# A change to a kernel

A Trainium2 kernel in raw Bass. Each change is traced through the code before it is run; then its result is given, and at the end why.

## The inputs

From the reference program:

~~~python
D_MODEL = 1024
BATCH = 1
SEQ = 512
DEPTH = 2
CHUNK = 64
Q_BLOCK = 128
N_MEM = 256
MAX_STREAM_OFFSET = 4096
LN_EPS = 1e-5
RMS_EPS = 1e-6
DA_HEAD_DIM = 64
DA_V_DIM = 2 * DA_HEAD_DIM
DA_WIDTH = D_MODEL // 2
DA_HEADS = DA_WIDTH // DA_V_DIM
DA_QK = 2 * DA_HEADS * DA_HEAD_DIM
ROPE_THETA = 10000.0
RW_HEAD_DIM = 64
RW_WIDTH = D_MODEL // 4
RW_HEADS = RW_WIDTH // RW_HEAD_DIM
RW_DECAY_RANK = 32
RW_AAA_RANK = 32
RW_GATE_RANK = 64
RW_IN = 3 * RW_WIDTH + RW_DECAY_RANK + RW_AAA_RANK + RW_GATE_RANK
RW_SPLITS = tuple(int(v) for v in np.cumsum([RW_WIDTH, RW_WIDTH, RW_WIDTH, RW_DECAY_RANK, RW_AAA_RANK]))
RW_DECAY_SCALE = math.exp(-0.5)
RW_LNX_EPS = 64e-5
S5_WIDTH = D_MODEL - DA_WIDTH - RW_WIDTH
S5_GROUP_CH = 16
S5_GROUPS = S5_WIDTH // S5_GROUP_CH
S5_STATE = 64
MIX_WIDTH = DA_WIDTH + RW_WIDTH + S5_WIDTH
IN_SIZES = (DA_QK, DA_QK, DA_WIDTH, RW_IN, S5_WIDTH)
IN_WIDTH = sum(IN_SIZES)
IN_SPLITS = tuple(int(v) for v in np.cumsum(IN_SIZES)[:-1])
~~~

The reference program's inputs, by name, type and shape:

~~~text
x: float32 [1, 512, 1024]
mem: float32 [1, 256, 1024]
positions: int32 [1, 512]
w_in: float32 [2, 1024, 2688]
da_lam_q1: float32 [2, 64]
da_lam_k1: float32 [2, 64]
da_lam_q2: float32 [2, 64]
da_lam_k2: float32 [2, 64]
da_subln_g: float32 [2, 128]
rw_mu: float32 [2, 896]
rw_w0: float32 [2, 256]
rw_w2: float32 [2, 32, 256]
rw_a0: float32 [2, 256]
rw_a2: float32 [2, 32, 256]
rw_g2: float32 [2, 64, 256]
rw_k_k: float32 [2, 256]
rw_k_a: float32 [2, 256]
rw_r_k: float32 [2, 4, 64]
rw_lnx_g: float32 [2, 256]
rw_lnx_b: float32 [2, 256]
s5_a_re: float32 [2, 16, 64]
s5_a_im: float32 [2, 16, 64]
s5_b_re: float32 [2, 16, 64, 16]
s5_b_im: float32 [2, 16, 64, 16]
s5_c_re: float32 [2, 16, 16, 64]
s5_c_im: float32 [2, 16, 16, 64]
s5_d: float32 [2, 256]
s5_log_step: float32 [2, 16]
s5_glu_w: float32 [2, 256, 256]
s5_glu_b: float32 [2, 256]
s5_out_g: float32 [2, 256]
w_out: float32 [2, 1024, 1024]
ln1_g: float32 [2, 1024]
ln1_b: float32 [2, 1024]
ca_wq: float32 [2, 1024, 1024]
ca_wkv: float32 [2, 1024, 2048]
ca_wo: float32 [2, 1024, 1024]
ln2_g: float32 [2, 1024]
ln2_b: float32 [2, 1024]
ffn_w_up: float32 [2, 1024, 5632]
ffn_conv_w: float32 [2, 3, 2816]
ffn_conv_b: float32 [2, 2816]
ffn_w_down: float32 [2, 2816, 1024]
ln3_g: float32 [2, 1024]
ln3_b: float32 [2, 1024]
~~~

## The kernel

This version passes the check below. Parts that the changes do not touch are left out, as marked.

~~~python
import math
from contextlib import ExitStack
import numpy as np
import concourse.bass as bass
from concourse import mybir
DEPTH, D, T = 2, 1024, 512
P = 128
KT, NT = D // P, T // P
DA_HEADS, DA_W = 4, 512
RW_W, RW_IN, RW_TILES = 256, 896, 7
S5_W, S5_GROUPS, S5_STATE, S5_CH = 256, 16, 64, 16
S5_TILES = S5_GROUPS * S5_STATE // P
IN_W = 3 * DA_W + RW_IN + S5_W
N_MEM, MT, MEM_HEADS = 256, 2, 4
D_FF = 2816
FT = D_FF // P
CH = 64
# ... lines 18 to 25 left out
TWO_PI_SAFE = 6.283184
# ... lines 27 to 30 left out
C_EYE = 8 * P
C_S5M = C_EYE + CH
# ... lines 33 to 38 left out
C_W = C_SC + len(SC)
LEVELS = [2, 4, 8, 16, 32]
S1 = {}
S2 = {}
# ... lines 43 to 91 left out
def build(nc, io):
# ... lines 93 to 95 left out
    with ctx:
# ... lines 97 to 99 left out
        xT = sb("xT", [P, KT, T])
# ... lines 101 to 103 left out
        ropeC, ropeS = sb("ropeC", [P, T]), sb("ropeS", [P, T])
        K = sb("consts", [P, C_W])
        lev = sb("level_masks", [P, len(LEVELS), 2, P])
        lnrow = sb("lnrow", [P, 2, D])
        col1, col2, col3 = sb("col1", [P, S1_N]), sb("col2", [P, S2_N]), sb("col3", [P, 24])
        stat = sb("stat", [P, 2, 40])
        lamc = sb("lamc", [P, 4])
        s5c = sb("s5c", [P, 24, S5_TILES])
        arena = sb("arena", [P, 24448])
        def view(at, *shape):
            n = int(np.prod(shape))
            assert at + n <= 24448, (at, n)
            v = arena[:, at:at + n]
            if len(shape) == 2:
                v = v.rearrange("p (a b) -> p a b", b=shape[1])
            if len(shape) == 3:
                v = v.rearrange("p (a b c) -> p a b c", b=shape[1], c=shape[2])
            return v
        qT, kT, vtok = view(0, 4, T), view(2048, 4, T), view(4096, NT, DA_W)
        PR = view(6144, RW_TILES, T + 2)
        uT = view(9744, 2, T)
        lrw = view(10768, RW_W)
        bn = view(11024, 2, S5_TILES, S5_CH)
        cn = view(11280, 2, 2, P)
        WK = 11792
        gluw = view(WK, 2, S5_W)
        AP_ = view(WK + 512, 4, T)
        aT = view(WK + 2560, 4, T)
        oh, osq, orr = view(WK + 4608, T), view(WK + 5120, T), view(WK + 5632, T)
# ... lines 133 to 144 stand in the diff
        rP = view(R + 7680, NCH, CH + 1)
        vT_, bT_, kT_ = (view(R + 8200 + 512 * i, NT, P) for i in range(3))
        zA = view(R + 9736, 2, NT * P)
        uw = view(R + 10760, 2, NT * P)
        rZ = view(R + 512 * 7, 2, NT * P)
        rH, rS, rG, rQ = rw["K"], rw["iP"], rw["Bh"], rw["Kh"]
        rY = uT[:, 0, :]
        assert R + 11784 <= 24448
# ... lines 153 to 163 left out
        def const(name):
            i = C_SC + list(SC).index(name)
            return K[:, i:i + 1]
        ident, ones, bones, rot = (K[:, c:c + P] for c in (C_ID, C_ONE, C_BONE, C_ROT))
# ... lines 168 to 173 left out
        S = {}
# ... lines 175 to 192 left out
        def raises(name):
            S[name].n += 1
            return S[name].h, 1
        def latest(name):
            return S[name].h, S[name].n
        def bank(g):
            return banks[groups[g][0]]
        def fills(g):
            return S[f"bank{groups[g][0]}_filled"].h, 1
        def filled(g):
            return S[f"bank{groups[g][0]}_filled"].h, groups[g][1] + 1
        def empties(g):
            return S[f"bank{groups[g][0]}_emptied"].h, 1
        def emptied(g):
            return S[f"bank{groups[g][0]}_emptied"].h, groups[g][1] + 1
        def free_for(g):
            return S[f"bank{groups[g][0]}_emptied"].h, groups[g][1]
        def chan(w, c0, n=256):
            return ("chan", w, c0, n)
# ... lines 212 to 218 stand in the diff
        chunks += [chan("ca_wq", 256 * i) for i in range(4)]
        chunks += [chan("ca_wkv", 256 * i) for i in range(4)]
        chunks += [tok("ca_wkv", 4 * i, 4, D + 512 * h) for h in range(2) for i in range(2)]
        chunks += [tok("ca_wo", 4 * i, 4, 512 * h) for h in range(2) for i in range(2)]
        for i in range(FT // 2):
            chunks += [chan("ffn_w_up", 256 * i), chan("ffn_w_up", D_FF + 256 * i)]
        chunks += [tok("ffn_w_down", 4 * i, min(4, FT - 4 * i), 0) for i in range(6)]
        def slot(c):
            v = ring[:, c % RING, :]
            kind = chunks[c]
# ... lines 229 to 242 left out
            with eng.Fori(0, DEPTH) as l:
                new_segment()
                body(l)
                rest()
        @block.tensor
# ... lines 248 to 257 stand in the diff
                return banks[b]
            mm = nc.tensor.matmul
            def next_chunk():
                c = state["chunk"]
                state["chunk"] += 1
                return c, slot(c)
            def loaded(c):
                return S[f"slot{c % RING}_loaded"].h, 16 * (c // RING + 1)
            def used_with_group(c, g):
                used[c] = filled(g)
            def used_with_step(c):
                one = raises("chunk_used")
                used[c] = latest("chunk_used")
                return one
            def transposes(g, srcs):
                ps = take_bank(g)
                pe.wait_ge(*free_for(g))
                for i, s in enumerate(srcs):
                    ins = nc.tensor.transpose(ps[:, i * P:(i + 1) * P], s, ident)
                ins.then_inc(*fills(g))
            def to_channels(tag, t):
# ... lines 279 to 284 stand in the diff
                    pe.wait_ge(*loaded(c))
                    for j in range(chunks[c][3] // P):
                        g = names.pop(0)
                        ps = take_bank(g)
                        pe.wait_ge(*free_for(g))
# ... lines 290 to 296 stand in the diff
                        g = f"{tag}{t}{h}"
                        ps = take_bank(g)
                        pe.wait_ge(*free_for(g))
                        for k in range(KT):
                            ins = mm(ps[:, :], lhs[:, k, t * P:(t + 1) * P], weights(h, k), start=k == 0, stop=k == KT - 1)
                        ins.then_inc(*fills(g))
                return g
            def four_chunks(tag, lhs):
                cs = [next_chunk() for _ in range(4)]
                for c, _ in cs:
                    pe.wait_ge(*loaded(c))
                g = project_tokens_resident(tag, lhs, lambda h, k: cs[2 * h + k // 4][1][:, k % 4, :])
                for c, _ in cs:
                    used_with_group(c, g)
            def prologue():
                fresh()
                pe.wait_ge(S["small_loaded"].h, 16 * 6)
# ... lines 314 to 346 stand in the diff
                    pe.wait_ge(*free_for(f"glu{n}"))
# ... lines 348 to 359 stand in the diff
                    h, i = todo[n]
                    for s in range(2):
                        g = f"sc{h}{i}{s}"
                        ps = take_bank(g)
                        pe.wait_ge(*free_for(g))
                        r = slice(64 * s, 64 * s + 64)
                        mm(ps[:, 0:(i + 1) * P], qT[r, h, i * P:(i + 1) * P], kT[r, h, 0:(i + 1) * P], start=True, stop=False)
                        ins = mm(ps[:, i * P + 64:(i + 1) * P], K[0:1, C_MROW:C_MROW + P], K[0:1, C_NEG:C_NEG + CH],
                                 start=False, stop=True)
                        ins.then_inc(*fills(g))
                def weights(n):
# ... lines 371 to 373 left out
                    if i == NT - 1:
# ... lines 375 to 377 left out
                        pe.wait_ge(*free_for(f"o{h}"))
                        for b in range(NT):
                            ins = mm(ps[:, b * P:T], vtok[:, b, h * P:(h + 1) * P], aT[:, b, b * P:T], start=b == 0, stop=b == NT - 1)
                        ins.then_inc(*fills(f"o{h}"))
                def norm(h):
                    pe.wait_ge(*emptied(f"o{h}"))
                    ps = take_bank(f"oss{h}")
                    pe.wait_ge(*free_for(f"oss{h}"))
                    mm(ps[:, :], ones, osq, start=True, stop=True).then_inc(*fills(f"oss{h}"))
# ... lines 387 to 539 left out
            def cross():
# ... lines 541 to 549 left out
                def weights(n):
# ... lines 551 to 553 left out
                    if i == NT - 1:
                        for ii in range(NT):
                            pe.wait_ge(*emptied(f"pT{h}{ii}"))
                        for d in range(2):
                            g = f"co{h}{d}"
                            ps = take_bank(g)
                            pe.wait_ge(*free_for(g))
                            for m in range(MT):
                                ins = mm(ps[:, :], mV[:, m, (2 * h + d) * P:(2 * h + d + 1) * P], pT2[:, m, :], start=m == 0, stop=m == 1)
                            ins.then_inc(*fills(g))
# ... lines 564 to 568 left out
            def body(l):
# ... lines 570 to 573 left out
                for i, n in enumerate((S1_N, S2_N, 24)):
                    ps = take_bank(f"sheet{i}")
                    pe.wait_ge(*free_for(f"sheet{i}"))
                    nc.tensor.transpose(ps[:, 0:n], sheet[0:n, i, :], ident[0:n, 0:n]).then_inc(*fills(f"sheet{i}"))
                ps = take_bank("cT")
                pe.wait_ge(*free_for("cT"))
                for i in range(2):
                    for ct in range(2):
                        ins = nc.tensor.transpose(ps[:, (2 * i + ct) * P:(2 * i + ct + 1) * P], cn[:, i, ct, :], ident)
                ins.then_inc(*fills("cT"))
                pe.wait_ge(S["lam_row"].h, 1)
                ps = take_bank("lam")
                pe.wait_ge(*free_for("lam"))
                mm(ps[:, 0:2], ones[0:1, :], lamr[0:1, 4, 0:2], start=True, stop=True).then_inc(*fills("lam"))
                for t in range(NT):
                    for h in range(2):
# ... lines 590 to 625 stand in the diff
                attention()
                for j in range(2):
                    rwkv(j)
                pe.wait_ge(S["hT_s5"].h, 2)
# ... lines 630 to 640 left out
                for h in range(2):
                    vs = [take_bank(f"mv{m}{h}") for m in range(MT)]
                    for m in range(MT):
                        pe.wait_ge(*free_for(f"mv{m}{h}"))
                    for half in range(2):
                        c, w = next_chunk()
                        pe.wait_ge(*loaded(c))
                        for m in range(MT):
                            for k in range(4):
                                kk = 4 * half + k
                                ins = mm(vs[m][:, :], memT[:, kk, m * P:(m + 1) * P], w[:, k, :], start=kk == 0, stop=kk == KT - 1)
                            if half:
                                ins.then_inc(*fills(f"mv{m}{h}"))
# ... lines 654 to 683 left out
                for i in range(6):
                    c, w = next_chunk()
                    pe.wait_ge(*loaded(c))
                    for t in range(NT):
                        for k in range(chunks[c][3]):
                            kk = 4 * i + k
# ... lines 690 to 707 left out
        def _(sp):
# ... lines 709 to 727 left out
            with sp.Fori(0, DEPTH) as l:
                new_segment()
                def layer_chunk(c):
                    kind = chunks[c]
# ... lines 732 to 773 left out
        def _(act):
# ... lines 775 to 789 left out
            def body(l):
# ... lines 791 to 795 left out
                def copy_out(g, dst, n=T):
                    act.wait_ge(*filled(g))
                    ps = bank(g)
                    A(dst, ps[:, 0:n], ACT.Copy).then_inc(*empties(g))
                    act.wait_ge(*emptied(g))
                def channels_out(tag, t):
                    for h in range(2):
# ... lines 803 to 805 left out
                        A(xT[:, 4 * h:4 * h + 4, t * P:(t + 1) * P], ps[:, :].rearrange("p (k t) -> p k t", k=4), ACT.Copy).then_inc(*empties(g))
                        act.wait_ge(*emptied(g))
                def layer_norm(n, t):
                    act.wait_ge(S["ln_var"].h, NT * n + t + 1)
                    v = stat[:, t % 2, 1:2]
                    A(v, v, ACT.Ln, bias=const("ln_eps")).then_inc(*raises("act_step"))
                    act.wait_ge(*latest("act_step"))
                    A(v, v, ACT.Exp, scale=-0.5).then_inc(*raises("ln_rstd"))
# ... lines 814 to 821 left out
                A(s5c[:, 0, :], col3[:, 0:8], ACT.Exp).then_inc(*raises("s5_col_a"))
                act.wait_ge(*latest("s5_col_a"))
                act.wait_ge(S["s5_col_v"].h, 2)
                A(s5c[:, 3, :], s5c[:, 1, :], ACT.Exp).then_inc(*raises("s5_col_a"))
                act.wait_ge(*latest("s5_col_a"))
                A(s5c[:, 8, :], s5c[:, 5, :], ACT.Sin).then_inc(*raises("act_step"))
                act.wait_ge(*latest("act_step"))
                A(s5c[:, 9, :], s5c[:, 5, :], ACT.Abs).then_inc(*raises("act_step"))
                act.wait_ge(*latest("act_step"))
                A(s5c[:, 9, :], s5c[:, 9, :], ACT.Sin, bias=const("half_pi"), scale=-1.0).then_inc(*raises("s5_col_a"))
                act.wait_ge(*latest("s5_col_a"))
                act.wait_ge(*filled("cT"))
                ps = bank("cT")
                A(cT[:, 0:2, :], ps[:, 0:2 * P].rearrange("p (a b) -> p a b", a=2), ACT.Copy).then_inc(*raises("act_step"))
# ... lines 836 to 867 stand in the diff
                    A(s_r[:, n, :], ps[:, :], ACT.Sigmoid, bias=col2[:, S2["s5_glu_b"][0] + n:S2["s5_glu_b"][0] + n + 1]).then_inc(*empties(f"glu{n}"))
                    act.wait_ge(*emptied(f"glu{n}"))
# ... lines 870 to 875 stand in the diff
                act.wait_ge(*latest("act_step"))
                A(yT[:, 1, :], yT[:, 0, :], ACT.Exp, scale=-0.5).then_inc(*empties("s5ss"))
                act.wait_ge(*emptied("s5ss"))
                def attn_head_out(h):
# ... lines 880 to 883 left out
                    A(oh, ps[:, :], ACT.Copy).then_inc(*raises("act_step"))
                    act.wait_ge(*latest("act_step"))
                    A(osq, ps[:, :], ACT.Square).then_inc(*empties(f"o{h}"))
                    act.wait_ge(*emptied(f"o{h}"))
                def attn_head_norm(h):
                    act.wait_ge(*filled(f"oss{h}"))
                    ps = bank(f"oss{h}")
                    A(orr, ps[:, :], ACT.Ln, bias=const("rms_eps"), scale=1.0 / P).then_inc(*empties(f"oss{h}"))
                    act.wait_ge(*emptied(f"oss{h}"))
                    A(orr, orr, ACT.Exp, scale=-0.5).then_inc(*raises("attn_rs"))
                    act.wait_ge(*latest("attn_rs"))
                def attn_weights_out(n):
# ... lines 896 to 901 left out
                    A(aT[:, 0:i + 1, i * P:(i + 1) * P], ps[:, 0:(i + 1) * P].rearrange("p (a b) -> p a b", a=i + 1), ACT.Copy).then_inc(*empties(g))
                    act.wait_ge(*emptied(g))
                for n in range(DA_HEADS * NT + 1):
                    h, i = n // NT, n % NT
                    if n < DA_HEADS * NT:
                        for s in range(2):
# ... lines 908 to 913 left out
                            A(AP_[:, 2 * (n % 2) + s, 0:(i + 1) * P], ps[:, 0:(i + 1) * P], ACT.Exp,
                                   bias=stat[:, n % 2, 4 + s:5 + s], scale=0.125, accum_out=stat[:, n % 2, 6 + s:7 + s]).then_inc(*empties(g))
# ... lines 916 to 1065 left out
        def _(dve):
            V = nc.vector
            tt, ts, stt = V.tensor_tensor, V.tensor_scalar, V.scalar_tensor_tensor
            mult, add, sub = ALU.mult, ALU.add, ALU.subtract
# ... lines 1070 to 1085 left out
                V.tensor_copy(posf, posr.bitcast(i32)).then_inc(*raises("dve_step"))
# ... lines 1087 to 1090 left out
            def body(l):
# ... lines 1092 to 1142 left out
                rho, sn, cs = s[3], s[8], s[9]
                tt(s[10], rho, cs, mult).then_inc(*raises("dve_step"))
                dve.wait_ge(*latest("dve_step"))
                ts(s[10], s[10], -1.0, None, add).then_inc(*raises("dve_step"))
# ... lines 1147 to 1153 left out
                tt(s[12], s[12], s[13], add).then_inc(*raises("dve_step"))
                dve.wait_ge(*latest("dve_step"))
                V.reciprocal(s[12], s[12]).then_inc(*raises("dve_step"))
# ... lines 1157 to 1161 left out
                tt(s[13], s[13], s[14], add).then_inc(*raises("dve_step"))
# ... lines 1163 to 1168 left out
                dve.wait_ge(*latest("dve_step"))
                tt(s[14], s[14], s[15], sub).then_inc(*raises("dve_step"))
                dve.wait_ge(*latest("dve_step"))
                tt(s[14], s[14], s[12], mult).then_inc(*raises("dve_step"))
                dve.wait_ge(*latest("dve_step"))
# ... lines 1174 to 1270 stand in the diff
                    tt(zT[:, n, :], zT[:, n, :], s_r[:, n, :], mult).then_inc(*raises("s5_g"))
                    dve.wait_ge(*latest("s5_g"))
                dve.wait_ge(*emptied("s5ss"))
                dve.wait_ge(*filled(f"v{NT - 1}"))
                for ct in range(2):
                    g0 = S2["s5_out_g"][0] + ct
                    stt(hT[:, 6 + ct, :], zT[:, ct, :], col2[:, g0:g0 + 1], yT[:, 1, :], mult, mult).then_inc(*raises("hT_s5"))
                    dve.wait_ge(*latest("hT_s5"))
                def head_out(h):
                    dve.wait_ge(S["attn_rs"].h, h + 1)
                    stt(hT[:, h, :], oh, lamc[:, 2:3], orr, mult, mult).then_inc(*raises("hT_da"))
                    dve.wait_ge(*latest("hT_da"))
                for n in range(DA_HEADS * NT):
# ... lines 1284 to 1286 left out
                    for b in range(2):
                        dve.wait_ge(*filled(f"sc{h}{i}{b}"))
                        ps = bank(f"sc{h}{i}{b}")
                        V.reduce_max(st[:, 8 + b:9 + b], ps[:, 0:w], AX.X).then_inc(*raises("dve_step"))
                        dve.wait_ge(*latest("dve_step"))
                        ts(st[:, 4 + b:5 + b], st[:, 8 + b:9 + b], -0.125, None, mult).then_inc(*raises("attn_max"))
# ... lines 1293 to 1295 left out
                    V.reciprocal(st[:, 6:8], st[:, 6:8]).then_inc(*raises("dve_step"))
# ... lines 1297 to 1325 left out
                        V.tensor_tensor_scan(rP[:, c, 1:], t0[:, c * CH:(c + 1) * CH], zero, 1.0, mult, add).then_inc(*raises("dve_step"))
# ... lines 1327 to 1479 left out
                for i in range(FT):
# ... lines 1481 to 1484 left out
                    ts(fc, a[:, 2:T + 2], w(2), col1[:, 3 * FT + i:3 * FT + i + 1], mult, add).then_inc(*raises("dve_step"))
                    dve.wait_ge(*latest("dve_step"))
                    stt(fc, a[:, 1:T + 1], w(1), fc, mult, add).then_inc(*raises("dve_step"))
                    dve.wait_ge(*latest("dve_step"))
                    stt(fc, a[:, 0:T], w(0), fc, mult, add).then_inc(*raises("ffn_c"))
# ... lines 1490 to 1495 left out
                for t in range(NT):
# ... lines 1497 to 1499 left out
                    stt(xx, xx, ALPHA, ps[:, :], mult, add).then_inc(*empties(f"dn{t}0"))
# ... lines 1501 to 1505 left out
        def _(pool):
            G = nc.gpsimd
            def prologue():
                pass
            def body(l):
# ... lines 1511 to 1529 stand in the diff
                    for t in range(NT):
                        pool.wait_ge(S["ln_hat"].h, NT * n + t + 1)
                        G.tensor_tensor(x[:, t, :], x[:, t, :], lnrow[:, 0, :], ALU.mult).then_inc(*raises("pool_step"))
                        pool.wait_ge(*latest("pool_step"))
                        G.tensor_tensor(x[:, t, :], x[:, t, :], lnrow[:, 1, :], ALU.add).then_inc(*raises("ln_out"))
# ... lines 1535 to 1556 left out
~~~

## The check

Each version is built for the chip and then run in the instruction-level simulator with its race detector on. The run must end, and the outputs must be finite and agree with the reference within bounds. A version can fail by a data race, a semaphore race, a deadlock, NaN or inf, wrong values, a read of memory that it has not written, or a refusal by the build. The simulator fills memory that was never written with NaN and refuses most reads of bytes that still belong to an earlier tile.

## Change 1, to the kernel above

~~~diff
--- before.py
+++ after.py
@@ -133,12 +133,17 @@
         S = WK + 6144
         cT = view(S, 4, P)
         bpad, bT, cpad = view(S + 512, 2, P), view(S + 768, 2, P), view(S + 1024, 2, P)
-        s_c, s_s = view(S + 1280, T), view(S + 1792, T)
+        s_cos = [view(S + 1280, T), view(S + 5376, T)]
+        s_sin = [view(S + 1792, T), view(S + 5888, T)]
         s_m = [view(S + 2304 + 512 * i, T) for i in range(4)]
         s_z = [view(S + 4352 + 512 * i, T) for i in range(2)]
-        s_x = [view(S + 5376 + 512 * i, T) for i in range(2)]
         assert S + 6400 <= 24448
+        s_turn, s_round = view(WK + 512, T), view(WK + 1024, T)
+        rope_a, rope_b = view(WK + 1536, T), view(WK + 2048, T)
+        s_n = [view(WK + 2560 + 512 * i, T) for i in range(4)]
         yT, zT, s_r = view(WK + 4608, 2, T), view(WK + 2560, 2, T), view(WK + 512, 2, T)
+        shifted = view(WK + 5632, T)
+        b_parts = view(WK + 5632, 4, S5_CH)
         R = WK + 512
         rw = {n: view(R + 512 * i, T) for i, n in enumerate(
             ["LR", "a", "g", "t0", "iP", "kk", "kmod", "A", "B", "Bh", "K", "Kh", "R", "bonus", "t1"])}
@@ -212,7 +217,7 @@
         def tok(w, k0, nk, n0):
             return ("tok", w, k0, nk, n0)
         RW0 = 3 * DA_W
-        chunks = [chan("w_in", RW0 + 256 * i) for i in range(4)] + [chan("w_in", RW0 + 1024, 128)]
+        chunks = [chan("w_in", RW0 + RW_IN)] + [chan("w_in", RW0 + 256 * i) for i in range(3)] + [chan("w_in", RW0 + 768, 128)]
         chunks += [chan("w_in", 256 * i) for i in range(4)]
         chunks += [tok("w_in", 4 * i, 4, 2 * DA_W) for i in range(2)]
         chunks += [tok("w_out", 4 * i, 4, 512 * h) for h in range(2) for i in range(2)]
@@ -248,10 +253,14 @@
         def _(pe):
             state = {}
             def fresh():
-                state.update(rot=0, long=0, uses=[0] * 8, chunk=0)
-            def take_bank(g, long=False):
-                b = 6 + state["long"] % 2 if long else state["rot"] % 6
-                state["long" if long else "rot"] += 1
+                state.update(uses=[0] * 8, chunk=0)
+                share_banks(turn=[0, 1, 2, 3, 4, 5, 6, 7])
+            def share_banks(**pools):
+                state["pools"] = pools
+            def take_bank(g, kind="turn"):
+                pool = state["pools"][kind]
+                b = pool.pop(0)
+                pool.append(b)
                 assert g not in groups, g
                 groups[g] = (b, state["uses"][b])
                 state["uses"][b] += 1
@@ -279,6 +288,9 @@
                 for h in range(2):
                     transposes(f"{tag}{t}{h}", [x[:, t, (4 * h + i) * P:(4 * h + i + 1) * P] for i in range(4)])
             def project_channels(names, rhs, n=T):
+                for _ in projection_steps(names, rhs, n):
+                    pass
+            def projection_steps(names, rhs, n=T):
                 names = list(names)
                 while names:
                     c, w = next_chunk()
@@ -290,7 +302,9 @@
                         for k in range(KT):
                             ins = mm(ps[:, 0:n], w[:, k, j * P:(j + 1) * P], rhs[:, k, :], start=k == 0, stop=k == KT - 1)
                         ins.then_inc(*fills(g))
-                    used_with_group(c, g)
+                        if j == chunks[c][3] // P - 1:
+                            used_with_group(c, g)
+                        yield g
             def project_tokens_resident(tag, lhs, weights):
                 for t in range(NT):
                     for h in range(2):
@@ -314,33 +328,33 @@
                 for m in range(MT):
                     for h in range(2):
                         transposes(f"mem{m}{h}", [memtok[:, m, (4 * h + i) * P:(4 * h + i + 1) * P] for i in range(4)])
-            def s5_main(j):
-                ct, jj = j // 4, j % 4
+            def s5_inputs_T(j):
                 pe.wait_ge(S["s5_b"].h, j + 1)
                 ps = take_bank(f"bT{j}")
                 pe.wait_ge(*free_for(f"bT{j}"))
                 for i in range(2):
                     ins = nc.tensor.transpose(ps[:, i * P:(i + 1) * P], bpad[:, i, :], ident)
                 ins.then_inc(*fills(f"bT{j}"))
+            def s5_inputs(j):
                 pe.wait_ge(*emptied(f"bT{j}"))
                 for i in range(2):
-                    ps = take_bank(f"bu{j}{i}")
+                    ps = take_bank(f"bu{j}{i}", "s5_in")
                     pe.wait_ge(*free_for(f"bu{j}{i}"))
-                    mm(ps[:, :], bT[:, i, :], uT[:, ct, :], start=True, stop=True).then_inc(*fills(f"bu{j}{i}"))
+                    mm(ps[:, :], bT[:, i, :], uT[:, j // 4, :], start=True, stop=True).then_inc(*fills(f"bu{j}{i}"))
             def s5_out(j):
                 ct, jj = j // 4, j % 4
                 if jj == 0:
-                    state["y"] = take_bank(f"y{ct}", long=True)
+                    state["y"] = take_bank(f"y{ct}", "s5_y")
                     pe.wait_ge(*free_for(f"y{ct}"))
                 pe.wait_ge(S["s5_x"].h, 2 * (j + 1))
                 pe.wait_ge(S["s5_c"].h, j + 1)
                 for i in range(2):
-                    ins = mm(state["y"][:, :], cpad[:, i, :], s_x[i], start=jj == 0 and i == 0, stop=jj == 3 and i == 1)
+                    ins = mm(state["y"][:, :], cpad[:, i, :], s_n[2 * i], start=jj == 0 and i == 0, stop=jj == 3 and i == 1)
                 if jj == 3:
                     ins.then_inc(*fills(f"y{ct}"))
                 else:
                     ins.then_inc(S["s5_y"].h, 1)
-            def s5_tail():
+            def s5_gate():
                 pe.wait_ge(S["s5_z"].h, 2)
                 for n in range(2):
                     ps = take_bank(f"glu{n}")
@@ -348,12 +362,41 @@
                     for k in range(2):
                         ins = mm(ps[:, :], gluw[:, k, n * P:(n + 1) * P], zT[:, k, :], start=k == 0, stop=k == 1)
                     ins.then_inc(*fills(f"glu{n}"))
+            def s5_norm():
                 pe.wait_ge(S["s5_sq"].h, 1)
                 ps = take_bank("s5ss")
                 pe.wait_ge(*free_for("s5ss"))
                 for k in range(2):
                     ins = mm(ps[:, :], ones, s_r[:, k, :], start=k == 0, stop=k == 1)
                 ins.then_inc(*fills("s5ss"))
+            def mixer_projections():
+                for _ in projection_steps([f"rw{i}" for i in range(RW_TILES)], xT):
+                    yield
+                for i, nm in enumerate(projection_steps([f"q{i}" for i in range(4)] + [f"k{i}" for i in range(4)], xT)):
+                    if i:
+                        rotate(i - 1)
+                    yield
+                cs = [next_chunk() for _ in range(2)]
+                for c, _ in cs:
+                    pe.wait_ge(*loaded(c))
+                for t in range(NT):
+                    g = f"v{t}"
+                    ps = take_bank(g)
+                    pe.wait_ge(*free_for(g))
+                    for k in range(KT):
+                        ins = mm(ps[:, :], xT[:, k, t * P:(t + 1) * P], cs[k // 4][1][:, k % 4, :], start=k == 0, stop=k == KT - 1)
+                    ins.then_inc(*fills(g))
+                    if t == 0:
+                        rotate(7)
+                    if t == NT - 1:
+                        for c, _ in cs:
+                            used_with_group(c, g)
+                    yield
+            def rotate(i):
+                pe.wait_ge(*emptied(f"{'qk'[i // 4]}{i % 4}"))
+                ps = take_bank(f"rot{i}", "rot")
+                pe.wait_ge(*free_for(f"rot{i}"))
+                mm(ps[:, :], rot, (qT if i < 4 else kT)[:, i % 4, :], start=True, stop=True).then_inc(*fills(f"rot{i}"))
             def attention():
                 todo = [(h, i) for h in range(DA_HEADS) for i in range(NT)]
                 def scores(n):
@@ -590,36 +633,30 @@
                         pe.wait_ge(*emptied(f"x0{t}{h}"))
                 for nm in ("sheet0", "sheet1", "sheet2", "lam"):
                     pe.wait_ge(*emptied(nm))
-                project_channels([f"rw{i}" for i in range(RW_TILES)] + ["u0", "u1"], xT)
-                project_channels([f"q{i}" for i in range(4)] + [f"k{i}" for i in range(4)], xT)
-                for i in range(8):
-                    nm = f"{'qk'[i // 4]}{i % 4}"
-                    pe.wait_ge(*emptied(nm))
-                    ps = take_bank(f"rot{i}")
-                    pe.wait_ge(*free_for(f"rot{i}"))
-                    mm(ps[:, :], rot, (qT if i < 4 else kT)[:, i % 4, :], start=True, stop=True).then_inc(*fills(f"rot{i}"))
-                vs = [take_bank(f"v{t}") for t in range(NT)]
-                for t in range(NT):
-                    pe.wait_ge(*free_for(f"v{t}"))
-                for half in range(2):
-                    c, w = next_chunk()
-                    pe.wait_ge(*loaded(c))
-                    for t in range(NT):
-                        for k in range(4):
-                            kk = 4 * half + k
-                            ins = mm(vs[t][:, :], xT[:, kk, t * P:(t + 1) * P], w[:, k, :], start=kk == 0, stop=kk == KT - 1)
-                        if half:
-                            ins.then_inc(*fills(f"v{t}"))
-                    if half:
-                        used_with_group(c, f"v{NT - 1}")
-                    else:
-                        ins.then_inc(*used_with_step(c))
+                share_banks(turn=[0, 1, 2], rot=[3, 7], s5_in=[4, 5], s5_y=[6])
+                project_channels(["u0", "u1"], xT)
+                steps = mixer_projections()
                 pe.wait_ge(*emptied("u0"))
                 pe.wait_ge(*emptied("u1"))
+                s5_inputs_T(0)
+                next(steps)
+                s5_inputs(0)
                 for j in range(S5_TILES):
-                    s5_main(j)
-                    s5_out(j)
-                s5_tail()
+                    next(steps)
+                    if j + 1 < S5_TILES:
+                        s5_inputs_T(j + 1)
+                    if j:
+                        s5_out(j - 1)
+                    next(steps)
+                    if j + 1 < S5_TILES:
+                        s5_inputs(j + 1)
+                s5_out(S5_TILES - 1)
+                next(steps)
+                s5_gate()
+                next(steps)
+                s5_norm()
+                assert next(steps, "done") == "done"
+                share_banks(turn=[0, 1, 2, 3, 4, 5, 6, 7])
                 for t in range(NT):
                     pe.wait_ge(*emptied(f"v{t}"))
                 pe.wait_ge(S["rope_done"].h, 8)
@@ -836,32 +873,43 @@
                 act.wait_ge(*latest("act_step"))
                 A(cT[:, 2:4, :], ps[:, 2 * P:].rearrange("p (a b) -> p a b", a=2), ACT.Copy, scale=-1.0).then_inc(*empties("cT"))
                 act.wait_ge(*emptied("cT"))
-                for i in range(RW_TILES):
-                    copy_out(f"rw{i}", PR[:, i, 2:T + 2])
+                def s5_tables(j):
+                    act.wait_ge(S["s5_tables"].h, j + 1)
+                    if j >= 2:
+                        act.wait_ge(S["s5_n"].h, 4 * (j - 1))
+                    A(s_sin[j % 2], s_turn, ACT.Sin, scale=TWO_PI_SAFE).then_inc(*raises("act_step"))
+                    act.wait_ge(*latest("act_step"))
+                    A(s_round, s_turn, ACT.Abs).then_inc(*raises("act_step"))
+                    act.wait_ge(*latest("act_step"))
+                    A(s_cos[j % 2], s_round, ACT.Sin, bias=const("half_pi"), scale=-TWO_PI_SAFE).then_inc(*raises("s5_col_a"))
+                    act.wait_ge(*latest("s5_col_a"))
+                def s5_inputs_T(j):
+                    act.wait_ge(*filled(f"bT{j}"))
+                    ps = bank(f"bT{j}")
+                    if j:
+                        act.wait_ge(*filled(f"bu{j - 1}1"))
+                    A(bT, ps[:, 0:2 * P].rearrange("p (a b) -> p a b", a=2), ACT.Copy).then_inc(*empties(f"bT{j}"))
+                    act.wait_ge(*emptied(f"bT{j}"))
                 copy_out("u0", uT[:, 0, :])
                 copy_out("u1", uT[:, 1, :])
-                for i in range(8):
-                    copy_out(f"{'qk'[i // 4]}{i % 4}", (qT if i < 4 else kT)[:, i % 4, :])
-                for t in range(NT):
-                    copy_out(f"v{t}", vtok[:, t, :])
+                results = [(f"rw{i}", PR[:, i, 2:T + 2]) for i in range(RW_TILES)]
+                results += [(f"q{i}", qT[:, i, :]) for i in range(4)] + [(f"k{i}", kT[:, i, :]) for i in range(4)]
+                results += [(f"v{t}", vtok[:, t, :]) for t in range(NT)]
+                s5_tables(0)
+                s5_inputs_T(0)
+                copy_out(*results[0])
                 for j in range(S5_TILES):
-                    act.wait_ge(S["s5_tables"].h, j + 1)
-                    if j:
-                        act.wait_ge(S["s5_n"].h, 4 * j)
-                    A(s_s, s_z[0], ACT.Sin, scale=TWO_PI_SAFE).then_inc(*raises("act_step"))
-                    act.wait_ge(*latest("act_step"))
-                    A(s_z[1], s_z[0], ACT.Abs).then_inc(*raises("act_step"))
-                    act.wait_ge(*latest("act_step"))
-                    A(s_c, s_z[1], ACT.Sin, bias=const("half_pi"), scale=-TWO_PI_SAFE).then_inc(*raises("s5_col_a"))
-                    act.wait_ge(*latest("s5_col_a"))
-                    act.wait_ge(*filled(f"bT{j}"))
-                    ps = bank(f"bT{j}")
-                    A(bT, ps[:, 0:2 * P].rearrange("p (a b) -> p a b", a=2), ACT.Copy).then_inc(*empties(f"bT{j}"))
-                    act.wait_ge(*emptied(f"bT{j}"))
+                    copy_out(*results[2 * j + 1])
+                    if j + 1 < S5_TILES:
+                        s5_tables(j + 1)
+                        s5_inputs_T(j + 1)
+                    copy_out(*results[2 * j + 2])
+                act.wait_ge(*filled("y1"))
                 for ct in range(2):
                     act.wait_ge(*emptied(f"y{ct}"))
                     A(zT[:, ct, :], yT[:, ct, :], ACT.Gelu_apprx_tanh).then_inc(*raises("s5_z"))
                     act.wait_ge(*latest("s5_z"))
+                copy_out(*results[-2])
                 for n in range(2):
                     act.wait_ge(*filled(f"glu{n}"))
                     ps = bank(f"glu{n}")
@@ -870,6 +918,7 @@
                 act.wait_ge(S["s5_g"].h, 2)
                 A(s_r, zT, ACT.Square).then_inc(*raises("s5_sq"))
                 act.wait_ge(*latest("s5_sq"))
+                copy_out(*results[-1])
                 act.wait_ge(*filled("s5ss"))
                 ps = bank("s5ss")
                 A(yT[:, 0, :], ps[:, :], ACT.Ln, bias=const("rms_eps"), scale=1.0 / S5_W).then_inc(*raises("act_step"))
@@ -1174,97 +1223,112 @@
                 dve.wait_ge(*emptied("cT"))
                 V.memset(PR[:, :, 0:2], 0.0).then_inc(*raises("dve_step"))
                 dve.wait_ge(*latest("dve_step"))
-                for i in range(RW_TILES):
+                def token_shift(i):
                     dve.wait_ge(*emptied(f"rw{i}"))
-                    tt(s_m[0], PR[:, i, 1:T + 1], PR[:, i, 2:T + 2], sub).then_inc(*raises("dve_step"))
-                    dve.wait_ge(*latest("dve_step"))
-                    stt(PR[:, i, 2:T + 2], s_m[0], col2[:, i:i + 1], PR[:, i, 2:T + 2], mult, add).then_inc(*raises("shift_done"))
+                    tt(shifted, PR[:, i, 1:T + 1], PR[:, i, 2:T + 2], sub).then_inc(*raises("dve_step"))
+                    dve.wait_ge(*latest("dve_step"))
+                    stt(PR[:, i, 2:T + 2], shifted, col2[:, i:i + 1], PR[:, i, 2:T + 2], mult, add).then_inc(*raises("shift_done"))
                     dve.wait_ge(*latest("shift_done"))
-                for i in range(8):
+                def rotary(i):
                     raw = (qT if i < 4 else kT)[:, i % 4, :]
                     dve.wait_ge(*filled(f"rot{i}"))
                     ps = bank(f"rot{i}")
-                    tt(s_m[1], ps[:, :], ropeS[:, :], mult).then_inc(*empties(f"rot{i}"))
+                    tt(rope_a, ps[:, :], ropeS[:, :], mult).then_inc(*empties(f"rot{i}"))
                     dve.wait_ge(*emptied(f"rot{i}"))
-                    tt(s_m[2], raw, ropeC[:, :], mult).then_inc(*raises("dve_step"))
-                    dve.wait_ge(*latest("dve_step"))
-                    tt(raw, s_m[1], s_m[2], add).then_inc(*raises("rope_done"))
+                    tt(rope_b, raw, ropeC[:, :], mult).then_inc(*raises("dve_step"))
+                    dve.wait_ge(*latest("dve_step"))
+                    tt(raw, rope_a, rope_b, add).then_inc(*raises("rope_done"))
                     dve.wait_ge(*latest("rope_done"))
                 iota = K[:, C_IOTA:C_IOTA + T]
-                for j in range(S5_TILES):
-                    ct, jj = j // 4, j % 4
-                    def c(i):
-                        return s5c[:, i, j:j + 1]
-                    mask = K[:, C_S5M + jj * P:C_S5M + (jj + 1) * P]
-                    q, m = s_z[0], s_z[1]
-                    ts(q, iota, c(7), None, mult).then_inc(*raises("dve_step"))
+                def s5_mask(j):
+                    return K[:, C_S5M + j % 4 * P:C_S5M + (j % 4 + 1) * P]
+                def s5_turns(j):
+                    q, m = s_turn, s_round
+                    ts(q, iota, s5c[:, 7, j:j + 1], None, mult).then_inc(*raises("dve_step"))
                     dve.wait_ge(*latest("dve_step"))
                     ts(m, q, ROUND, ROUND, add, sub).then_inc(*raises("dve_step"))
                     dve.wait_ge(*latest("dve_step"))
                     tt(q, q, m, sub).then_inc(*raises("dve_step"))
                     dve.wait_ge(*latest("dve_step"))
-                    stt(q, iota, c(6), q, mult, add).then_inc(*raises("dve_step"))
+                    stt(q, iota, s5c[:, 6, j:j + 1], q, mult, add).then_inc(*raises("dve_step"))
                     dve.wait_ge(*latest("dve_step"))
                     ts(m, q, ROUND, ROUND, add, sub).then_inc(*raises("dve_step"))
                     dve.wait_ge(*latest("dve_step"))
                     tt(q, q, m, sub).then_inc(*raises("s5_tables"))
                     dve.wait_ge(*latest("s5_tables"))
+                def s5_padded_b(j):
+                    gr, gi = s5c[:, 13, j:j + 1], s5c[:, 14, j:j + 1]
+                    br, bi = bn[:, 0, j, :], bn[:, 1, j, :]
+                    ts(b_parts[:, 0, :], bi, gi, None, mult).then_inc(*raises("dve_step"))
+                    dve.wait_ge(*latest("dve_step"))
+                    ts(b_parts[:, 1, :], bi, gr, None, mult).then_inc(*raises("dve_step"))
+                    dve.wait_ge(*latest("dve_step"))
+                    stt(b_parts[:, 2, :], br, gr, b_parts[:, 0, :], mult, sub).then_inc(*raises("dve_step"))
+                    dve.wait_ge(*latest("dve_step"))
+                    stt(b_parts[:, 3, :], br, gi, b_parts[:, 1, :], mult, add).then_inc(*raises("dve_step"))
+                    dve.wait_ge(*latest("dve_step"))
                     if j:
-                        dve.wait_ge(S["s5_x"].h, 2 * j)
-                    br, bi = bn[:, 0, j, :], bn[:, 1, j, :]
-                    b4 = s_m[0][:, 0:64].rearrange("p (a b) -> p a b", b=16)
-                    ts(b4[:, 0, :], bi, c(14), None, mult).then_inc(*raises("dve_step"))
-                    dve.wait_ge(*latest("dve_step"))
-                    ts(b4[:, 1, :], bi, c(13), None, mult).then_inc(*raises("dve_step"))
-                    dve.wait_ge(*latest("dve_step"))
-                    stt(b4[:, 2, :], br, c(13), b4[:, 0, :], mult, sub).then_inc(*raises("dve_step"))
-                    dve.wait_ge(*latest("dve_step"))
-                    stt(b4[:, 3, :], br, c(14), b4[:, 1, :], mult, add).then_inc(*raises("dve_step"))
-                    dve.wait_ge(*latest("dve_step"))
-                    if j:
-                        dve.wait_ge(*emptied(f"bT{j - 1}"))
+                        dve.wait_ge(*filled(f"bT{j - 1}"))
                     for i in range(2):
-                        tt(bpad[:, i, :].rearrange("p (g h) -> p g h", h=16), b4[:, 2 + i, :].unsqueeze(1).to_broadcast([P, 8, 16]),
-                                mask.rearrange("p (g h) -> p g h", h=16), mult).then_inc(*raises("s5_b" if i else "dve_step"))
+                        tt(bpad[:, i, :].rearrange("p (g h) -> p g h", h=16), b_parts[:, 2 + i, :].unsqueeze(1).to_broadcast([P, 8, 16]),
+                                s5_mask(j).rearrange("p (g h) -> p g h", h=16), mult).then_inc(*raises("s5_b" if i else "dve_step"))
                         dve.wait_ge(*latest("s5_b" if i else "dve_step"))
-                    if j:
-                        if jj == 0:
-                            dve.wait_ge(*filled(f"y{ct - 1}"))
-                        else:
-                            dve.wait_ge(S["s5_y"].h, j - ct)
-                    for i in range(2):
-                        tt(cpad[:, i, :], cT[:, 2 * i + ct, :], mask, mult).then_inc(*raises("s5_c" if i else "dve_step"))
-                        dve.wait_ge(*latest("s5_c" if i else "dve_step"))
+                def s5_skip(ct):
+                    dve.wait_ge(*filled(f"y{ct}"))
+                    ps = bank(f"y{ct}")
+                    stt(yT[:, ct, :], uT[:, ct, :], col2[:, S2["s5_d"][0] + ct:S2["s5_d"][0] + ct + 1], ps[:, :], mult, add).then_inc(*empties(f"y{ct}"))
+                    dve.wait_ge(*emptied(f"y{ct}"))
+                s5_turns(0)
+                s5_padded_b(0)
+                for j in range(S5_TILES):
+                    ct = j // 4
+                    cos, sin = s_cos[j % 2], s_sin[j % 2]
                     dve.wait_ge(S["s5_col_a"].h, 4 + j)
                     dve.wait_ge(*filled(f"bu{j}0"))
                     pr = bank(f"bu{j}0")
                     dve.wait_ge(*filled(f"bu{j}1"))
                     pi = bank(f"bu{j}1")
-                    tt(s_m[0], pr[:, :], s_c, mult).then_inc(*raises("dve_step"))
-                    dve.wait_ge(*latest("dve_step"))
-                    tt(s_m[1], pi[:, :], s_s, mult).then_inc(*raises("dve_step"))
-                    dve.wait_ge(*latest("dve_step"))
-                    tt(s_m[2], pi[:, :], s_c, mult).then_inc(*empties(f"bu{j}1"))
+                    tt(s_m[0], pr[:, :], cos, mult).then_inc(*raises("dve_step"))
+                    dve.wait_ge(*latest("dve_step"))
+                    tt(s_m[1], pi[:, :], sin, mult).then_inc(*raises("dve_step"))
+                    dve.wait_ge(*latest("dve_step"))
+                    tt(s_m[2], pi[:, :], cos, mult).then_inc(*empties(f"bu{j}1"))
                     dve.wait_ge(*emptied(f"bu{j}1"))
-                    tt(s_m[3], pr[:, :], s_s, mult).then_inc(*empties(f"bu{j}0"))
+                    tt(s_m[3], pr[:, :], sin, mult).then_inc(*empties(f"bu{j}0"))
                     dve.wait_ge(*emptied(f"bu{j}0"))
+                    if j + 1 < S5_TILES:
+                        s5_turns(j + 1)
+                        s5_padded_b(j + 1)
+                    for i in range(2 * j, min(2 * j + 2, RW_TILES)):
+                        token_shift(i)
+                    if j >= 4:
+                        rotary(2 * j - 8)
+                        if j < 7:
+                            rotary(2 * j - 7)
                     dve.wait_ge(S["s5_w"].h, 2 * j + 2)
                     for i in range(2):
-                        V.tensor_tensor_scan(s_z[i], c(3).to_broadcast([P, T]), s_x[i], 0.0, mult, add).then_inc(*raises("dve_step"))
+                        V.tensor_tensor_scan(s_z[i], s5c[:, 3, j:j + 1].to_broadcast([P, T]), s_m[2 * i], 0.0, mult, add).then_inc(*raises("dve_step"))
                         dve.wait_ge(*latest("dve_step"))
-                    tt(s_m[0], s_z[0], s_c, mult).then_inc(*raises("s5_n"))
+                    if j:
+                        if j % 4 == 0:
+                            dve.wait_ge(*filled(f"y{ct - 1}"))
+                        else:
+                            dve.wait_ge(S["s5_y"].h, j - ct)
+                    tt(s_n[0], s_z[0], cos, mult).then_inc(*raises("s5_n"))
                     dve.wait_ge(*latest("s5_n"))
-                    tt(s_m[1], s_z[1], s_s, mult).then_inc(*raises("s5_n"))
+                    tt(s_n[1], s_z[1], sin, mult).then_inc(*raises("s5_n"))
                     dve.wait_ge(*latest("s5_n"))
-                    tt(s_m[2], s_z[0], s_s, mult).then_inc(*raises("s5_n"))
+                    tt(s_n[2], s_z[0], sin, mult).then_inc(*raises("s5_n"))
                     dve.wait_ge(*latest("s5_n"))
-                    tt(s_m[3], s_z[1], s_c, mult).then_inc(*raises("s5_n"))
+                    tt(s_n[3], s_z[1], cos, mult).then_inc(*raises("s5_n"))
                     dve.wait_ge(*latest("s5_n"))
-                    if jj == 3:
-                        dve.wait_ge(*filled(f"y{ct}"))
-                        ps = bank(f"y{ct}")
-                        stt(yT[:, ct, :], uT[:, ct, :], col2[:, S2["s5_d"][0] + ct:S2["s5_d"][0] + ct + 1], ps[:, :], mult, add).then_inc(*empties(f"y{ct}"))
-                        dve.wait_ge(*emptied(f"y{ct}"))
+                    for i in range(2):
+                        tt(cpad[:, i, :], cT[:, 2 * i + ct, :], s5_mask(j), mult).then_inc(*raises("s5_c" if i else "dve_step"))
+                        dve.wait_ge(*latest("s5_c" if i else "dve_step"))
+                    if j == 4:
+                        s5_skip(0)
+                rotary(7)
+                s5_skip(1)
                 dve.wait_ge(*filled("glu1"))
                 for n in range(2):
                     dve.wait_ge(*emptied(f"glu{n}"))
@@ -1511,19 +1575,14 @@
                 for j in range(S5_TILES):
                     pool.wait_ge(*emptied(f"bu{j}1"))
                     pool.wait_ge(*emptied(f"bu{j}0"))
-                    if j:
-                        if j % 4 == 0:
-                            pool.wait_ge(*filled(f"y{j // 4 - 1}"))
-                        else:
-                            pool.wait_ge(S["s5_y"].h, j - j // 4)
-                    G.tensor_tensor(s_x[0], s_m[0], s_m[1], ALU.add).then_inc(*raises("s5_w"))
+                    G.tensor_tensor(s_m[0], s_m[0], s_m[1], ALU.add).then_inc(*raises("s5_w"))
                     pool.wait_ge(*latest("s5_w"))
-                    G.tensor_tensor(s_x[1], s_m[2], s_m[3], ALU.subtract).then_inc(*raises("s5_w"))
+                    G.tensor_tensor(s_m[2], s_m[2], s_m[3], ALU.subtract).then_inc(*raises("s5_w"))
                     pool.wait_ge(*latest("s5_w"))
                     pool.wait_ge(S["s5_n"].h, 4 * j + 4)
-                    G.tensor_tensor(s_x[0], s_m[0], s_m[1], ALU.subtract).then_inc(*raises("s5_x"))
+                    G.tensor_tensor(s_n[0], s_n[0], s_n[1], ALU.subtract).then_inc(*raises("s5_x"))
                     pool.wait_ge(*latest("s5_x"))
-                    G.tensor_tensor(s_x[1], s_m[2], s_m[3], ALU.add).then_inc(*raises("s5_x"))
+                    G.tensor_tensor(s_n[2], s_n[2], s_n[3], ALU.add).then_inc(*raises("s5_x"))
                     pool.wait_ge(*latest("s5_x"))
                 for n in range(3):
                     pool.wait_ge(S["rows_loaded"].h, 32 * (n + 1))
~~~

### Trace

1. Inventory.
- Views: two `s_cos`/`s_sin` pairs; `s_x` goes; new `s_turn`, `s_round`, `rope_a`, `rope_b`, `s_n`, `shifted`, `b_parts`.
- Chunk list: the u chunk moves first.
- `take_bank`: pools replace the 6+2 rotation.
- `projection_steps` yields per tile.
- PE: S5 is split into `s5_inputs_T`, `s5_inputs`, `s5_out`, `s5_gate`, `s5_norm`; new `mixer_projections`, `rotate` and interleaved body.
- ACT: `s5_tables`, `s5_inputs_T`, `results` interleaved with copies.
- DVE: shift, rotary and S5 steps interleaved.
- Pool: in place on `s_m` and `s_n`, with the `s5_y` wait removed.

2. Space. S = 17936. `s_cos` takes S+1280 and S+5376, `s_sin` S+1792 and S+5888, the last ending at S+6400 = 24336, under 24448 words. `s_m` is S+2304..4352 and `s_z` S+4352..5376. From WK: `s_turn` 512..1024, `s_round` ..1536, `rope_a` ..2048, `rope_b` ..2560, `s_n` 2560..4608, `yT` 4608..5632, `shifted` 5632..6144. Overlaps left: `s_r` on `s_turn`/`s_round`, `zT` on `s_n[0]`, `s_n[1]`, and `b_parts` on `shifted`. The last pair is DVE only, and each use waits on its own step.

3. Chunks. The u chunk covers RW0+896..1152. The rw chunks are 256·3+128 = 896, seven tiles. The total stays five, and `project_channels(["u0","u1"])` uses exactly one. Generator yields are 7+8+4 = 19. Calls of `next` are 1+16+1+1 = 19, and the twentieth returns "done". `used_with_group` runs before the last yield of each chunk, and both v chunks are marked at t = 3.

4. Do ACT copies follow the same order? `results` 0..6 are rw, 7..14 q/k, 15..18 v. PE issues index 0, then 2j+1 and 2j+2 per trip, then 17 and 18. ACT copies the same indices, with `results[-2]` = 17 and `results[-1]` = 18. They agree.

5. Banks. The turn pool gives u0→0, u1→1, bT0→2, rw0→0. Each trip gives 1, bT→2, 0. In trip 7 there is no bT, so v0→1, v1→2, then v2→0, glu0→1, glu1→2, v3→0, s5ss→1. `bu` sits on 4 and 5, `y` on 6, `rot` on 3 and 7. v3 needs v2 emptied, and ACT copies v2 before glu. s5ss needs glu0 emptied, which precedes `s5_sq`. Every take is guarded by `free_for`, with counts per bank that carry over from the earlier eight-way rotation. Fills come only from PE, and a bank's successive empties are separated by a fill, so no wait can be met by a stray increment.

6. Could the first trips deadlock? DVE runs `s5_turns(0)` and `s5_padded_b(0)`, giving `s5_tables` 1 and `s5_b` 1. PE transposes bT0 and issues rw0. ACT does tables(0), bT0 and rw0. PE issues bu0. DVE j=0 waits `s5_col_a` 4, and three printed increments precede tables(0), so that value is met by tables(0). It then makes the products, turns(1), padded_b(1) with `filled(bT0)`, and shifts 0 and 1. The shift of rw1 needs result 1, which ACT copies before it asks for tables(1). PE's bT1 needs `s5_b` 2, raised before those shifts. No cycle.

7. Middle trip, j=4. DVE wants rot0 and rot1. rotate(0) is issued with index 8 in trip 3, rotate(1) with index 9 at the start of trip 4. rotate(1) waits `emptied(q1)`, result 8, copied in ACT's trip 3. rotate(2), with index 10, needs bank 3 back from rotary(0), which runs in DVE's trip 4 before any wait on later PE work. DVE then waits `filled(y0)`; PE's `s5_out(3)` stands before index 10 and needs `s5_x` 8 and `s5_c` 4, both from trip 3. The `s5_inputs_T(5)` ahead of it needs `s5_b` 6, raised before rotary(0). y1 takes bank 6 at `s5_out(4)` in PE trip 5 and needs y0 emptied; `s5_skip(0)` ends DVE trip 4. This runs.

8. Last trip. DVE j=7 does rotary(6), issued with index 14, then waits `s5_y` ≥ 7-1 = 6, which is outputs 0,1,2,4,5,6; out(6) follows index 15 in PE trip 7. rotate(7) follows v0 and needs k3 emptied (result 14) and rot5 emptied in DVE trip 6. After the loop come rotary(7) and `s5_skip(1)`. PE's out(7) needs only `s5_x` 16 and `s5_c` 8. ACT then waits `filled("y1")`. It ends.

9. Is `s_turn`/`s_round` overwritten while ACT reads it? `s5_turns(j+1)` follows DVE's wait for `s5_col_a` 4+j, raised by the cos `Sin`, ACT's last reader. `s_cos[j%2]` is rewritten after `s5_n` ≥ 4(j-1), the last product of trip j-2. For j=2 the value is 4. Closed.

10. Is `bT` overwritten under the bu matmuls? Of the two bu fills, ACT waits only `filled(f"bu{j - 1}1")`. The bu0 matmul also reads `bT`, on another semaphore. The Trainium skill's TensorE page says matmuls start and complete in program order, so the later fill covers the earlier read. `bpad` is rewritten after `filled(bT{j-1})`, which sits on the second transpose.

11. Pool in place. `s_m[0]` and `s_m[2]` are summed after both `emptied(bu)` waits, and `s_m[0]`, `s_m[1]` finished earlier since DVE waited `dve_step`. The scan reads them after `s5_w` 2j+2. DVE's next `s_m` writes come after that. `s_n` is rewritten after the `s5_y` or `filled(y)` wait; that out waited `s5_x`, so the Pool reads of `s_n[1]` and `s_n[3]` are covered too. `cpad` writes stand behind the same wait. The removed Pool wait guarded `s_x`, which is gone. No Pool operand is in PSUM.

12. Overlaps at the tail. Gelu writes `zT` over `s_n[0..1]` after `filled("y1")`, so out(7) has read them. `s_r` is written after ACT's own last table. AP_ covers `rope_a` and `rope_b`, but scores wait `rope_done` 8. The `hT` write keeps `filled(v3)`, now the last reader of `xT` in issue order.

13. Arithmetic. `gi` is column 14 and `gr` column 13: br·gr−bi·gi and br·gi+bi·gr, as before. Each DVE product takes at most one PSUM input. Output uses `s_n[0]`, `s_n[2]` against `cpad` 0 and 1, as `s_x` 0 and 1 did.

14. Unseen. Whether left-out lines still use `long=` or `s_x`, or keep `lamr` or `sheet` in WK+512 on, cannot be read here. DVE now writes `s_turn` before the rw projections, ordered only by its earlier waits.

15. Weighing. No printed line gives a fault. The riskiest new access is ACT's write of `bT` while the previous inputs run, closed by `filled(f"bu{j - 1}1")` and in-order matmuls. The remaining risk is an early write into the WK region against an unseen view. The forecast is a pass.

Verdict before the run: it passes the check (chance of passing: 77 in 100).

### Result

The version passed the check.

## Why change 1 passed

A near version failed with a data race:

~~~text
RaceCondition: Single-core race (core 0)
WRITE(arena) without proper synchronization with prior op READ(arena) which is PE instruction #263, but this WRITE is only synchronized with PE instructions through #262.
Prior Instruction I-460 :  PE Matmult wait:S[s5_c]>=8 out=[dt.float32@bank6_set:[[512, 128], [1, 512]]] in=[dt.float32@arena_set+14352:[[24448, 128], [1, 512]], dt.float32@arena_set+18960:[[24448, 128], [1, 128]]] start_tensor_calc=False stop_tensor_calc=False tile_size=(128, 128) tile_position=(0, 0) 
[cut]
~~~

From that version to this one:

~~~diff
--- before.py
+++ after.py
@@ -905,4 +905,5 @@
                         s5_inputs_T(j + 1)
                     copy_out(*results[2 * j + 2])
+                act.wait_ge(*filled("y1"))
                 for ct in range(2):
                     act.wait_ge(*emptied(f"y{ct}"))
~~~

The easiest place to break is the first Gelu. It writes `zT[:, 0, :]`, and `zT` starts at WK+2560 = 14352, the same words as `s_n[0]`. The last output matmul pair, `s5_out(7)`, reads `s_n[0]` and `s_n[2]`. The loop's own wait for ct=0 is only `emptied("y0")`, met by `s5_skip(0)` at the end of DVE trip 4. ACT's last copy before Gelu is `results[16]`, v1, and PE issues v1 before `s5_out(7)`. None of this orders the Gelu write after the last read.

`act.wait_ge(*filled("y1"))` does. That fill sits on the second matmul of `s5_out(7)`, after the `s_n[0]` read. The Trainium skill's TensorE page says matmuls complete in program order. For ct=1, `emptied("y1")` already implied it.

The near version lacks only that line. Its message names the reader: a matmul waiting `s5_c` >= 8, output in bank 6, inputs at arena+14352 (`s_n[0]`) and arena+18960 (`cpad[:, 0, :]`), the first of the last pair. The WRITE is cut from the message. It is likely the ct=0 Gelu, ordered only through instruction #262, likely the end of v1.

The rule that a write must be ordered after an earlier read of the same bytes comes from the message.

On a chip. No chip run of this version is shown, and a pass in the simulator leaves that open.

The trace in hindsight. The forecast was right. Step 12 decided it, closing the `zT` overlap with `filled("y1")`, the very line whose absence fails in the near version.

Step 12 is false in "so out(7) has read them", said of `s_n[0..1]`: out(7) reads `s_n[0]` and `s_n[2]`. `s_n[1]` is last read by Pool, and out(7)'s wait on `s5_x` >= 16 covers that.

Step 2's list of overlaps is incomplete. By the printed views `AP_` also lies on `s_turn`, `s_round`, `rope_a` and `rope_b`, `aT` on `s_n`, `oh` and `osq` on `yT`, and `orr` on `shifted`; step 12 takes up only `AP_` on the two rope views.

Step 15 ranked the `bT` write as riskiest; the run of the near version points at `zT`. Counts recomputed in steps 3 to 9 hold: 19 yields, banks, `s5_y` 6.

Step 12's remark on `hT` and `xT`, and step 14, rest on left-out lines. The pass settles step 14's doubts for the simulator only.

To carry over. When a change places a software-pipelined loop's operands on the words of a buffer written after the loop, as `s_n` on `zT` here, check each of those later writes, the first one included: the wait must cover the final read, here `filled("y1")`, and not just an earlier group's `emptied("y0")`.
